# A change to a kernel

A Trainium2 kernel in raw Bass. Each change is traced through the code before it is run; then its result is given, and at the end why.

## The inputs

From the reference program:

~~~python
D_MODEL = 1024
BATCH = 1
SEQ = 256
DEPTH = 2
GRID_W = 64
CTX_LEN = 256
HEAD_DIM = 64
BLOCK = 128
WINDOW = 128
ROPE_BASE = 10000.0
NORM_EPS = 1e-6
NEG_INF = -1e30
N_BRANCH = 4
BRANCH_WIDTH = 256
RW_HEADS = 4
RW_WIDTH = RW_HEADS * HEAD_DIM
RW_DECAY_LORA = 64
RW_AAA_LORA = 64
RW_MV_LORA = 32
RW_GATE_LORA = 128
RW_GN_EPS = 64e-5
SW_HEADS = 4
SW_KV_HEADS = 2
MLA_HEADS = 4
MLA_NOPE = 64
MLA_ROPE = 32
MLA_V = 64
MLA_Q_RANK = 256
MLA_KV_RANK = 128
GA_HEADS = 4
GA_KV_HEADS = 2
D_FF = 3584
N_EXPERTS = 8
TOP_K = 2
D_FF_EXPERT = 3584
MOE_BLOCK = 128
IN_WIDTHS = (4 * RW_WIDTH,
             SW_HEADS * HEAD_DIM, SW_KV_HEADS * HEAD_DIM, SW_KV_HEADS * HEAD_DIM,
             MLA_Q_RANK, MLA_KV_RANK, MLA_ROPE,
             GA_HEADS * HEAD_DIM, GA_KV_HEADS * HEAD_DIM, GA_KV_HEADS * HEAD_DIM,
             N_BRANCH * D_MODEL)
kernel_name = 'hybrid_flow_backbone'
~~~

The reference program's inputs, by name, type and shape:

~~~text
x: float32 [1, 256, 1024]
c: float32 [1, 1024]
ctx: float32 [1, 256, 1024]
c_ctx: float32 [1024]
w_mod: float32 [2, 1024, 6144]
b_mod: float32 [2, 6144]
norm1: float32 [2, 1024]
norm2: float32 [2, 1024]
w_in: float32 [2, 1024, 6560]
w_branch: float32 [2, 4, 256, 1024]
w_out: float32 [2, 1024, 1024]
rw_mu: float32 [2, 2, 1024]
rw_w0: float32 [2, 2, 256]
rw_w1: float32 [2, 2, 256, 64]
rw_w2: float32 [2, 2, 64, 256]
rw_a0: float32 [2, 2, 256]
rw_a1: float32 [2, 2, 256, 64]
rw_a2: float32 [2, 2, 64, 256]
rw_v0: float32 [1, 256]
rw_v1: float32 [1, 256, 32]
rw_v2: float32 [1, 32, 256]
rw_g1: float32 [2, 256, 128]
rw_g2: float32 [2, 128, 256]
rw_k_k: float32 [2, 256]
rw_k_a: float32 [2, 256]
rw_r_k: float32 [2, 256]
rw_ln_w: float32 [2, 256]
rw_ln_b: float32 [2, 256]
sw_sink: float32 [2, 4]
mla_q_norm: float32 [2, 256]
mla_w_uq: float32 [2, 256, 384]
mla_kv_norm: float32 [2, 128]
mla_w_ukv: float32 [2, 128, 512]
ga_q_norm: float32 [2, 64]
ga_k_norm: float32 [2, 64]
ffn_w1: float32 [1, 1024, 3584]
ffn_w3: float32 [1, 1024, 3584]
ffn_w2: float32 [1, 3584, 1024]
moe_router: float32 [1, 1024, 8]
moe_w1: float32 [1, 8, 1024, 3584]
moe_w3: float32 [1, 8, 1024, 3584]
moe_w2: float32 [1, 8, 3584, 1024]
final_norm: float32 [1024]
~~~

## The kernel

This version passes the check below. Parts that the changes do not touch are left out, as marked.

~~~python
import numpy as np
import concourse.bass as bass
from concourse import mybir
from contextlib import ExitStack
P = 128
D = 1024
KD = D // P
CTX = 256
LAT = 256
TOK = CTX + LAT
DEPTH = 2
UW = 2048
UC = UW // KD
RING = 4
# ... lines 15 to 71 left out
NORM_MOD_COUNT = 5
EARLY_RING = 4
DENSE_UNITS = EARLY_RING + 2 * (MOD_UNITS - 2 * D // UC) + 2 * D // UC - NORM_MOD_COUNT + 2 * MIXER_UNITS + FFN_IN_UNITS + FFN_OUT_UNITS
EARLY_MODS = 2 * D // UC
EARLY_ORDER = [m for pair in range(EARLY_MODS // 2) for m in (pair, EARLY_MODS // 2 + pair)]
NORM_MODS = ([(1, EARLY_MODS + n) for n in range(3)], [(1, EARLY_MODS + 3 + n) for n in range(2)])
NORM_MOD_TILES = ((0, 4, 16), (30, 34))
assert NORM_MOD_COUNT == sum(len(mods) for mods in NORM_MODS)
ATTENTION_MODS = ([(0, m) for m in range(EARLY_MODS, MOD_UNITS)] + [(1, m) for m in range(EARLY_MODS)],
                  [(1, m) for m in range(EARLY_MODS + NORM_MOD_COUNT, MOD_UNITS)])
ATTENTION_IN = [EARLY_RING + PROJ_UNITS]
ATTENTION_IN.append(ATTENTION_IN[0] + len(ATTENTION_MODS[0]) + MERGE_UNITS + OUT_UNITS + FFN_IN_UNITS + FFN_OUT_UNITS
                    + PROJ_UNITS)
MOD_AT = {(0, m): n for n, m in enumerate(EARLY_ORDER[:EARLY_RING])}
# ... lines 86 to 99 left out
NORM_MOD_AT = DENSE_UNITS + EXPERTS * MOE_UNITS
EARLY_AT = NORM_MOD_AT + NORM_MOD_COUNT
ALL_UNITS = EARLY_AT + EARLY_MODS - EARLY_RING
# ... lines 103 to 147 left out
def backbone(nc, wstream, small, vecs, consts, router, xin, out, known):
# ... lines 149 to 151 left out
    with ctx:
# ... lines 153 to 158 left out
        ring = sb("ring", [P, RING, UW])
        high_at = nc.sbuf_base
        ring_at = high_at - 4 * RING * UW
# ... lines 162 to 194 left out
        unit_loaded = [sem(f"unit_loaded{i}") for i in range(RING)]
# ... lines 196 to 201 left out
        early_mod_loaded = [sem(f"early_mod_loaded{i}") for i in range(EARLY_MODS - EARLY_RING)]
# ... lines 203 to 298 left out
        wh = part("weights_high", [P, 4, HALF], high_at)
        ring_low = part("weights_low", [P, RING, UW], ring_at)
# ... lines 301 to 323 left out
        def early_room(i):
            return norm_mod_room(4 * i)
# ... lines 326 to 329 left out
        def slot_memory(s):
# ... lines 331 to 334 left out
            r = (DENSE_UNITS + s) % RING
            return (ring[:, r, :], ring_low[:, r, :]) if s < RING else (more[:, s - RING, :], more_low[:, s - RING, :])
# ... lines 337 to 365 left out
        chosen = order_room("chosen", [P, PASSES, EXPERTS], 160)
        chosen_of = order_room("chosen_of", [P, PASSES, EXPERTS], 272)
        halves_of = (T(10)[0:SMALL, :], T(11)[0:SMALL, :])
        gact = T(12).rearrange("p (a f) -> p a f", a=2)
        ghid = T(13).rearrange("p (a f) -> p a f", a=2)
        ys = part("y_rows_high", [P, D], tile_at(21))
        yl = part("y_rows_low", [P, D], tile_at(41))
        slot_gate = rs[:, 0:1]
        pm = T(23).rearrange("p (g t s) -> p g t s", g=2, t=2)
        ptg = part("slot_rows", [P, LAT], tile_at(24))
        gh2 = nc.alloc_sbuf_tensor_at("more_hidden", [P, FT, MORE], F32, offset=past_layers)
        gact2 = nc.alloc_sbuf_tensor_at("more_gact", [P, 2, 2, MORE], F32, offset=past_layers + 4 * FT * MORE)
        ptg2 = part("more_slot_rows", [P, LAT], past_layers + 4 * (FT + 4) * MORE)
        x2 = nc.alloc_sbuf_tensor_at("more_tokens", [P, KD, MORE], F32, offset=past_layers + 4 * ((FT + 4) * MORE + LAT))
        assert past_layers + 4 * ((FT + 4 + KD) * MORE + LAT) <= layers_at
        halves2 = nc.alloc_sbuf_tensor_at("more_halves", [P, 2, 2 * UC], F32, offset=state_at)
        ys2 = part("more_rows_high", [P, D // 2], hT_at)
        yl2 = part("more_rows_low", [P, D // 2], hT_at + 4 * (D // 2))
        slot_gate2 = rs[:, 1:2]
        pm2 = T(ROWS).rearrange("p (g t s) -> p g t s", g=2, t=2)
        more_products, more_scalars, more_vectors = sem("more_products"), sem("more_scalars"), sem("more_vectors")
        by_name.update({s.name: s for s in (more_products, more_scalars, more_vectors)})
        e_products, e_scalars, e_vectors = sem("e_products"), sem("e_scalars"), sem("e_vectors")
        moe_used = sem("moe_used")
        half_out, half_added = sem("half_out"), sem("half_added")
        by_name.update({s.name: s for s in (e_products, e_scalars, e_vectors, moe_used)})
        def per_pass(s):
            return MOE_UNITS if s is moe_used else book.known.get(("pass", s.name), 1)
        def in_pass(i, *step):
            name, value = book.known.get(step, ("e_products", 1))
            s = by_name[name]
            return s, (i + 1) * per_pass(s) + value
        BOUNDARY = [(name, b) for name in ("y kept", "gathered kept", "gathered low") for b in range(2)] + \
            [(name, q) for name in ("next high", "next low") for q in range(AHEAD - (name == "next low"))]
        def more_bank(p):
            return bank[(4, 0)[p] if p < 2 else 6 + p % 2]
        def is_small(i):
            return not isinstance(i, int) or i not in BIG_PASSES
        def small_turn(i):
            return PAIRS * (i - (sum(b < i for b in BIG_PASSES) if isinstance(i, int) else len(BIG_PASSES)))
        def pass_end(s, kind):
            mark = ("pass", s.name)
            assert book.known_next.get(mark, book.reached(s)) == book.reached(s), (mark, kind)
            book.known_next[mark] = book.reached(s)
            for step in BOUNDARY:
                name, value = book.marks.get((kind, *step), (None, 0))
                if name == s.name:
                    assert book.known_next.get(step, (name, value)) == (name, value), (step, kind)
                    book.known_next[step] = (name, value)
        block = ctx.enter_context(nc.Block())
        @block.sync
        def _(sp):
            sp.dma_start(vec[:], vecs).then_inc(vec_loaded, 16)
            for k in (0, KD // 2):
# ... lines 420 to 425 stand in the diff
                            LAYER_UNITS[0][DOWN_AT // 2] + RING: (1, done("w3", 0, FT - 1))}
            early_slots = {DENSE_UNITS - 3 * EARLY_SLOTS + 3 * s: s for s in range(EARLY_SLOTS)}
            for u in range(RING, DENSE_UNITS):
                if u in norm_mods_at:
                    part_, room_free = norm_mods_at[u]
                    sp.wait_ge(*room_free)
                    for i, t in enumerate(NORM_MOD_TILES[part_]):
                        sp.dma_start(norm_mod_room(t), wstream[NORM_MOD_AT + part_ * len(NORM_MODS[0]) + i])\
                            .then_inc(norm_mods_loaded, 16)
                if u in early_slots:
                    s = early_slots[u]
                    sp.wait_ge(*done("branch product", 1, 3))
                    sp.dma_start(moe_slot(0, s)[0], wstream[DENSE_UNITS + s]).then_inc(moe_loaded[s], 16)
                sp.wait_ge(unit_used, u - RING + 1)
# ... lines 440 to 448 stand in the diff
                    sp.dma_start(router_w[:], router).then_inc(router_loaded, 16)
            for s in range(EARLY_SLOTS, MOE_RING):
                if s < EARLY_SLOTS + RING:
                    sp.wait_ge(unit_used, DENSE_UNITS - RING + 1 + s - EARLY_SLOTS)
                else:
                    sp.wait_ge(*done("root", ("n2", 1)))
                sp.dma_start(moe_slot(0, s)[0], wstream[DENSE_UNITS + s]).then_inc(moe_loaded[s], 16)
            def first_unit(i):
                e = sp.value_load(over_i[0:1, bass.ds(i + 1, 1)], min_val=0, max_val=EXPERTS - 1)
                return sp.snap(e * MOE_UNITS + DENSE_UNITS)
            for i in range(EXPERTS):
                if i == 1:
                    sp.wait_ge(*done("over"))
                first = first_unit(i) if i else DENSE_UNITS
                for q in range(0 if i else MOE_RING, MOE_UNITS):
                    sp.wait_ge(moe_used, (i + 1) * MOE_UNITS + q - MOE_RING + 1)
                    sp.dma_start(moe_slot(i, q)[0], wstream[first + q]).then_inc(unit_landed(i, q)[0], 16)
            sp.wait_ge(*done("over again"))
            again = sp.value_load(over_i[0:1, 0:1], min_val=0, max_val=AGAIN)
            with sp.If(again > 0):
                sp.wait_ge(moe_used, (EXPERTS + 1) * MOE_UNITS)
                with sp.Fori(0, again) as j:
                    first = first_unit(j + EXPERTS)
                    for q in range(MOE_UNITS):
                        sp.wait_ge(moe_used, j * MOE_UNITS + ((EXPERTS + 1) * MOE_UNITS + q - AGAIN_RING + 1))
                        sp.dma_start(moe_slot(j, q)[0], wstream[first + q]).then_inc(again_loaded[q % AGAIN_RING], 16)
            for k in (0, KD // 2):
                sp.wait_ge(*done("final", k + KD // 2 - 1))
                sp.dma_start(out[:, k:k + KD // 2, :], hT[:, k:k + KD // 2, CTX:TOK]).then_inc(out_stored, 16)
            sp.wait_ge(out_stored, 32)
        @block.tensor
        def _(pe):
            def mm(o, lhsT, rhs, first=True, last=True):
                return nc.tensor.matmul(o, lhsT, rhs, start=first, stop=last)
            def unread(n, b, width=LAT):
                for _ in range(n):
                    mm(bank[b][:, 0:width], C("ones"), C("cos64", width) if width == LAT else C("ones", width))
            def three(o, left, right, first, last):
                mm(o, left[0], right[0], first, False)
                mm(o, left[0], right[1], False, False)
                return mm(o, left[1], right[0], False, last)
            half = [0]
            def next_half():
                j = half[0]
                half[0] += 1
                u, cols = half_at(j)
                pe.wait_ge(*done("weights low", j))
                return j, wh[:, j % 4, :], ring_low[:, u % RING, cols]
            def half_done(ins, j, *step):
                u, _ = half_at(j)
                ins.then_inc(*tick(unit_used if j % 2 else products, *step))
                book.same(step, ("used", j))
            def project(o, w, stage, l, cols, width=P):
                high, low = h_parts[stage]
                for k in range(KD):
                    pe.wait_ge(*done("h low", stage, l, k))
                    left = (w[0][:, k * P:k * P + width], w[1][:, k * P:k * P + width])
                    ins = three(o, left, (high[:, k, cols], low[:, k, cols]), k == 0, k == KD - 1)
                return ins
            def mod_row(l, m, b):
                u = MOD_AT[l, m]
                pe.wait_ge(unit_loaded[u % RING], 16 * (u // RING + 1))
                mod_row_of(ring[:, u % RING, :], b).then_inc(*tick(unit_used, "mod row product", l, m))
            def norm_mod_row(part_, i):
                (l, m), b = NORM_MODS[part_][i], norm_mods(part_)[1][i]
                pe.wait_ge(norm_mods_loaded, 16 * (len(NORM_MODS[0]) * (1 + part_) - part_))
                mod_row_of(norm_mod_room(NORM_MOD_TILES[part_][i]), b).then_inc(*tick(products, "mod row product", l, m))
            def norm_mod_turns(part_):
                for i, (l, m) in norm_mods(part_)[0]:
                    mod_turn(l, m, i, norm_mods(part_)[1][i])
            def mod_row_of(w, b):
                for k in range(KD):
                    for c in range(2):
                        g = 2 * (k % 2) + c
                        at = k * UC + c * P
                        ins = mm(bank[b][32 * g:32 * g + 32, 0:P], csil[:, k, :], w[:, at:at + P], k < 2, k >= KD - 2)
                return ins
            def mod_turn(l, m, half, b):
                pe.wait_ge(*done("mod row", l, m))
                mm(bank[b][:, UC:UC + 4], T(ROWS)[:, half * P:(half + 1) * P], C("sel", 4))\
                    .then_inc(*tick(products, "mod product", l, m))
            def early_row(n):
                m, b = EARLY_ORDER[n], early_banks(n)[0]
                if n < EARLY_RING:
                    mod_row(0, m, b)
                else:
                    pe.wait_ge(early_mod_loaded[n - EARLY_RING], 16)
                    mod_row_of(early_room(n - EARLY_RING), b).then_inc(*tick(products, "mod row product", 0, m))
            def early_turn(n):
                if n >= 2:
                    pe.wait_ge(*done("mod", 0, EARLY_ORDER[n - 2]))
                mod_turn(0, EARLY_ORDER[n], n % 2, early_banks(n)[1])
            def first_modulation():
                unread(30, 3, P)
                pe.wait_ge(*done("csil rest"))
                early_row(0)
                early_turn(0)
                early_row(1)
                mean_square_of_sum(("n1", 0), slice(0, TOK), 2)
                early_turn(1)
                early_row(2)
# ... lines 550 to 565 stand in the diff
                                           start=first and t == 0, stop=last, skip_group_check=True)
                return ins
            def mean_square_of_sum(tag, cols, b):
                pe.wait_ge(*done("square added", tag, KD - 2))
                token_sums(tag, cols, b, 0, True, False)
                pe.wait_ge(*done("square", tag, KD - 1))
                token_sums(tag, cols, b, KD - 1, False, True).then_inc(*tick(products, "mean square", tag))
            def spread_root(tag, cols, b):
                pe.wait_ge(*done("diagonal", tag))
                mm(bank[b][:, cols], C("ones"), T(NR[tag[0]])[:, cols]).then_inc(*tick(products, "root spread", tag))
            def project_two(o, stage, l, *steps, between=None):
                halves = [next_half() for _ in range(2)]
                high, low = h_parts[stage]
                for k in range(KD):
                    pe.wait_ge(*done("h low", stage, l, k))
                    at = slice(k * P, (k + 1) * P)
                    for b, (j, *w) in enumerate(halves):
                        ins = three(o[b][:], (w[0][:, at], w[1][:, at]), (high[:, k, :], low[:, k, :]), k == 0, k == KD - 1)
                        if k == KD - 1:
                            half_done(ins, j, *steps[b])
                    if between:
                        between(k)
            def rwkv_in(l):
                if l:
                    pe.wait_ge(*done("mod", *NORM_MODS[1][-1]))
                    project_two(bank[0:2], "rwkv", l, *(("f product", l, t) for t in IN_ORDER[0:2]))
                for i, t in enumerate(IN_ORDER):
                    if i >= 2:
                        j, *w = next_half()
                        if i >= 4:
                            pe.wait_ge(*done("f0", l, IN_ORDER[i - 4]))
                        half_done(project(bank[i % 4][:], w, "rwkv", l, slice(0, TOK)), j, "f product", l, t)
                    if i == 2:
                        inner(l)
                    if i == 3:
                        direction(l, 0)
                    if i == 4:
                        kk_sums(l)
                    if i == 5:
                        kk_spread(l)
                        gates_up(l)
                first_gram(l)
                second_decays(l)
            def inner(l):
                pe.wait_ge(small_loaded, 16 * (l + 1))
                pe.wait_ge(const_loaded, 32)
                for k in range(2):
                    pe.wait_ge(*done("shift", l, 6 + k))
                for n, name in enumerate(("w1", "a1", "g1") + (("v1",) if l else ())):
                    wid = 32 if name == "v1" else P
                    for k in range(2):
                        ins = mm(bank[4 + n][0:wid, :], S(name, k * wid, wid), T(Z_ + k), k == 0, k == 1)
                    ins.then_inc(*tick(products, "inner product", l, name))
            def direction(l, d):
                half_rows = slice(0, HD)
# ... lines 621 to 1097 left out
            def merge(l):
# ... lines 1099 to 1134 left out
                for t in range(2, KD):
# ... lines 1136 to 1139 left out
                    if l:
                        if t == 2:
                            pe.wait_ge(*done("router scaled"))
# ... lines 1143 to 1476 left out
        def _(act):
# ... lines 1478 to 1491 left out
            def squares(tag, cols, after, b=0, first_weights=None, begin=KD):
                f(nm[:, 3:4], V("eps"), ACT.Sqrt)
                for k in range(KD):
                    act.wait_ge(*done("residual", *after, k))
                    square(tag, k, cols)
                    if tag[0] == "n2" and k < KD // 2:
                        weights_high(LAYER_START[tag[1]] + OUT_AT + k + 5)
                    if k >= begin:
                        weights_high(first_weights + k - begin + 1)
# ... lines 1501 to 1503 left out
                if tag[0] == "n1":
                    weights_high(first_weights + 2)
# ... lines 1506 to 1509 left out
            def modulate(l, which, cols_of, stage=None, some=range(KD), between=None):
                for k in some:
                    act.wait_ge(*done("x scaled", (f"n{which}", l), k))
                    act.wait_ge(*done("gains", l, which - 1, k // 2))
                    act.wait_ge(*done("mod", l, EARLY_MODS // 2 + k // 2 if which == 1 else MOD_UNITS - 1))
                    for n, (cols, s) in enumerate(cols_of):
                        ins = f(hT[:, k, cols], hT[:, k, cols], ACT.Identity, scale=gain[:, l, which - 1, k, s:s + 1],
                                bias=modT[:, l, (which - 1) * 24 + k, s:s + 1])
                    ins.then_inc(*tick(scalars, "h", l, which, k))
                    if stage and k > some[0] + 1:
                        act.wait_ge(*done("h", l, which, k - 1))
                        h_high(stage, l, k - 1, slice(0, TOK))
                    if stage and k == some[0]:
                        act.wait_ge(*done("h", l, which, k))
                        h_high(stage, l, k, slice(0, TOK))
                        if between:
                            between()
                if stage and len(some) > 1:
                    act.wait_ge(*done("h", l, which, some[-1]))
                    h_high(stage, l, some[-1], slice(0, TOK))
            split = [0]
            def weights_high(upto):
                while split[0] < upto:
                    j = split[0]
                    split[0] += 1
                    u, cols = half_at(j)
                    act.wait_ge(unit_loaded[u % RING], 16 * (u // RING + 1))
                    if j >= 4:
                        act.wait_ge(*done("used", j - 4))
                    f(wh[:, j % 4, :], ring[:, u % RING, cols], ACT.Copy).then_inc(*tick(scalars, "weights high", j))
            act.wait_ge(vec_loaded, 16)
            f(csil[:, :, 0:2], V("c", 0, 16).rearrange("p (s k) -> p k s", s=2), ACT.Silu).then_inc(*tick(scalars, "silu c"))
            def mod_row(l, m, half, b):
                act.wait_ge(*done("mod row product", l, m))
                f(T(ROWS)[:, half * P:(half + 1) * P], bank[b][:, 0:P], ACT.Copy).then_inc(*tick(scalars, "mod row", l, m))
            def mod_bias(l, m, b):
                act.wait_ge(*done("mod product", l, m))
                for c in range(2):
                    ins = f(modT[:, l, 2 * m + c, :], bank[b][:, UC + 2 * c:UC + 2 * c + 2], ACT.Identity,
                            bias=V("b_mod", 48 * l + 2 * m + c))
                ins.then_inc(*tick(scalars, "mod", l, m))
            def take_norm_rows(part_, some):
                for i, (l, m) in norm_mods(part_)[0][some]:
                    mod_row(l, m, i, norm_mods(part_)[1][i])
            def take_norm_mods(part_):
                for i, (l, m) in norm_mods(part_)[0]:
                    mod_bias(l, m, norm_mods(part_)[1][i])
            both = [(slice(0, CTX), 1), (slice(CTX, TOK), 0)]
            f(nm[:, 3:4], V("eps"), ACT.Sqrt)
            act.wait_ge(x_loaded, 32)
            for k in range(KD):
                square(("n1", 0), k, slice(0, TOK))
            def early_row(n):
                if n >= 2:
                    act.wait_ge(*done("mod product", 0, EARLY_ORDER[n - 2]))
                mod_row(0, EARLY_ORDER[n], n % 2, early_banks(n)[0])
            def early_bias(n):
                mod_bias(0, EARLY_ORDER[n], early_banks(n)[1])
            early_row(0)
            early_bias(0)
            early_row(1)
# ... lines 1571 to 1582 stand in the diff
                if l == 1:
                    squares(("n1", l), slice(0, TOK), (0, 2), 3, at, KD - 1)
                    take_norm_rows(1, slice(0, 2))
                    modulate(l, 1, both, "rwkv", between=lambda: take_norm_mods(1))
                weights_high(at + 4)
                act.wait_ge(*done("shift weights", l))
                def inner():
                    for n, (name, func, dst) in enumerate((("w1", ACT.Tanh, TH_), ("a1", ACT.Copy, AH_),
                                                           ("g1", ACT.Sigmoid, GH_), ("v1", ACT.Copy, VH_))[:3 + l]):
                        act.wait_ge(*done("inner product", l, name))
                        wid = 32 if name == "v1" else P
                        f(T(dst)[0:wid, :], bank[4 + n][0:wid, :], func).then_inc(*tick(scalars, "inner", l, name))
                def decays(d):
                    for j in range(2):
                        act.wait_ge(*done("decay product", l, d, j))
                        f(X(d, LW_, j), bank[j if d else 4 + j][:], ACT.Sigmoid, bias=V("w0", l * 4 + d * 2 + j))\
                            .then_inc(*tick(scalars, "decay", l, d, j))
                def rates(d):
                    for j in range(2):
                        act.wait_ge(*done("rate product", l, d, j))
                        f(X(d, A_, j), bank[6 + j][:], ACT.Sigmoid, bias=V("a0", l * 4 + d * 2 + j))\
                            .then_inc(*tick(scalars, "rate read", l, d, j))
                def exps(d, j):
                    act.wait_ge(*done("sums", l, d, j))
                    excl, incl, inv = (((LW_, 1.0), (Q_, 1.0), (Q_, -1.0)) if d == 0 else
                                       ((Q_, -1.0), (LW_, -1.0), (LW_, 1.0)))
                    def by_chunk(i):
                        return X(d, i, j).rearrange("p (c t) -> p c t", c=NCH)
                    f(ar_of[d][:, j, :, 0, :], by_chunk(excl[0]), ACT.Exp, scale=excl[1])
                    f(ar_of[d][:, j, :, 1, :], by_chunk(incl[0]), ACT.Exp, scale=incl[1])
                    last_exps(d, j, inv)
                def last_exps(d, j, inv):
                    f(X(d, TMP_, j), X(d, inv[0], j), ACT.Exp, scale=inv[1]).then_inc(*tick(scalars, "exps", l, d, j))
                    if j:
                        f(edec[:, d], half[:, d], ACT.Exp).then_inc(*tick(scalars, "chunk decay", l, d))
                def second_exps(j, part_):
                    act.wait_ge(*done("sums", l, 1, j))
                    def by_chunk(i):
                        return X(1, i, j).rearrange("p (c t) -> p c t", c=NCH)
                    if part_ == 0:
                        f(ar_of[1][:, j, :, 0, :], by_chunk(Q_), ACT.Exp, scale=-1.0)
                    elif part_ == 1:
                        f(ar_of[1][:, j, :, 1, :], by_chunk(LW_), ACT.Exp, scale=-1.0)
                    else:
                        last_exps(1, j, (LW_, 1.0))
                def gates_up():
                    for j in range(2):
                        act.wait_ge(*done("g product", l, j))
                        f(T(G_ + j), bank[6 + j][:], ACT.Copy).then_inc(*tick(scalars, "g", l, j))
                    if l:
                        for j, tile in enumerate((GH_, VH_)):
                            act.wait_ge(*done("v product", l, j))
                            f(T(tile), bank[4 + j][:], ACT.Sigmoid, bias=V("v0", j)).then_inc(*tick(scalars, "v gate", l, j))
                for i, t in enumerate(IN_ORDER):
                    act.wait_ge(*done("f product", l, t))
# ... lines 1638 to 1641 left out
                    weights_high(min(at + i + 5, at + ATT_AT))
# ... lines 1643 to 1718 left out
                for n in range(8):
# ... lines 1720 to 1722 left out
                    if n in (5, 6):
                        weights_high(at + ATT_AT + 2 * n - 8)
# ... lines 1725 to 1736 left out
                weights_high(at + ATT_AT + 5)
                for j in range(2):
                    act.wait_ge(*done("y scaled", l, j))
                    f(T(Y_ + j)[:, cols], T(Y_ + j)[:, cols], ACT.Identity, scale=V("ln_w", 2 * l + j),
                      bias=V("ln_b", 2 * l + j)).then_inc(*tick(scalars, "y affine", l, j))
                weights_high(at + ATT_AT + 6)
                def taken(n):
# ... lines 1744 to 1747 left out
                    if n >= 2:
                        weights_high(at + min(ATT_AT + n + 5, GATE_AT))
# ... lines 1750 to 1825 left out
                for n in range(steps_of(l)):
# ... lines 1827 to 1841 left out
                    if GATE_AT < weights_due(l, n):
                        weights_high(at + min(weights_due(l, n), GATE_AT + 4))
# ... lines 1844 to 1850 left out
                for n in range(32):
# ... lines 1852 to 1858 left out
                    weights_high(at + GATE_AT + n // 8 * 10 + n % 8 + 5)
                for k in range(KD):
                    m_part(k)
                weights_high(at + OUT_AT + 4)
# ... lines 1863 to 1874 left out
                if l == 0:
                    weights_high(at + FFN_AT + 4)
# ... lines 1877 to 1879 left out
                    for t in range(FT):
# ... lines 1881 to 1884 left out
                        weights_high(at + FFN_AT + t // 2 * 4 + (5 if t % 2 == 0 else 8))
                        if t >= FT - 4:
                            hidden_high(t - FT + 4)
                    for k in range(FT):
                        weights_high(at + DOWN_AT + k + 1)
# ... lines 1890 to 2023 left out
        def _(dve):
# ... lines 2025 to 2034 left out
            def gains(l, which, pair=None):
                first, count = (0, KD) if pair is None else (2 * pair, 2)
                dve.wait_ge(*done("mod", l, (MOD_UNITS - 1 if which else EARLY_MODS - 1) if pair is None else
                                  EARLY_MODS // 2 + pair))
                sc = modT[:, l, 24 * which + 8 + first:24 * which + 8 + first + count, :]
                g = V(("norm1", "norm2")[which], KD * l + first, count).unsqueeze(2).to_broadcast([P, count, 2])
                step(vx.scalar_tensor_tensor(gain[:, l, which, first:first + count], sc, 1.0, g, ALU.add, ALU.mult),
                     "gains", l, which, first // 2)
                if pair is None:
                    for other in range(1, KD // 2):
                        book.same(("gains", l, which, 0), ("gains", l, which, other))
# ... lines 2046 to 2050 left out
                                      C("ident").unsqueeze(1).to_broadcast([P, n, P]),
                                      token_root[:, 0:n].unsqueeze(2).to_broadcast([P, n, P]), ALU.mult), "diagonal", tag)
            def logits():
                dve.wait_ge(*done("logits"))
                for t in range(2):
                    ins = vx.scalar_tensor_tensor(logit[:, t, :], bank[7][:, t * EXPERTS:(t + 1) * EXPERTS],
                                                  token_root[:, t:t + 1], shift_logit[:], ALU.mult, ALU.add)
                chain(ins)
            def pick_largest(n):
                pick = (pick1, pick2)[n]
                chain(vx.reduce_max(top[:, n, :], logit[:], AX.X))
                chain(vx.tensor_tensor(pick[:], logit[:], top[:, n, :].unsqueeze(2).to_broadcast([P, 2, 8]), ALU.is_equal))
            def count_equal(n):
                pick = (pick1, pick2)[n]
                for t in range(2):
                    ins = vx.tensor_tensor_scan(scan8[:, t, :], C("ones", 8), pick[:, t, :], 0.0, ALU.mult, ALU.add)
                chain(ins)
            def keep_first(n):
                pick = (pick1, pick2)[n]
                chain(vx.scalar_tensor_tensor(pick[:], scan8[:], 1.5, pick[:], ALU.is_lt, ALU.mult))
            def route_beside(k):
                if k == 1:
                    count_equal(0)
                if k == 2:
                    keep_first(0)
                    chain(vx.scalar_tensor_tensor(logit[:], pick1[:], NEG, logit[:], ALU.mult, ALU.add))
                if k == 3:
                    pick_largest(1)
                if k == 4:
                    count_equal(1)
                    keep_first(1)
                if k == 5:
                    step(vx.tensor_tensor(picked[:], pick1[:], pick2[:], ALU.add), "picks")
                    step(vx.tensor_tensor(topd[:], top[:, 1, :], top[:, 0, :], ALU.subtract), "top two")
            def early_row(n):
                m = EARLY_ORDER[n]
                dve.wait_ge(*done("mod row product", 0, m))
                if n >= 2:
                    dve.wait_ge(*done("mod product", 0, EARLY_ORDER[n - 2]))
                step(vx.tensor_copy(T(ROWS)[:, n % 2 * P:(n % 2 + 1) * P], bank[early_banks(n)[0]][:, 0:P]), "mod row", 0, m)
            def early_mod(n):
                m = EARLY_ORDER[n]
                dve.wait_ge(*done("mod product", 0, m))
                step(vx.tensor_tensor(modT[:, 0, 2 * m:2 * m + 2, :],
                                      bank[early_banks(n)[1]][:, UC:UC + 4].rearrange("p (c s) -> p c s", c=2),
                                      V("b_mod", 2 * m, 2).unsqueeze(2).to_broadcast([P, 2, 2]), ALU.add), "mod", 0, m)
            def first_scale():
                tag, cols = ("n1", 0), slice(0, TOK)
                def scaled(k):
                    step(vx.tensor_tensor(hT[:, k, cols], xT[:, k, cols], bank[2][:, cols], ALU.mult), "x scaled", tag, k)
                def low(k):
                    h_low("rwkv", 0, k, cols)
                for k in range(1, KD - 1):
                    add_square(tag, k, cols)
                dve.wait_ge(const_loaded, 16)
# ... lines 2106 to 2135 stand in the diff
                if tag == ("n2", 1):
                    vx.memset(pass_rank[:], -1.0)
                    vx.memset(pass_gate[:], 0.0)
                    vx.memset(ys[:, :].bitcast(F32), 0.0)
                diagonal(tag, cols)
                if beside:
                    beside()
                if tag == ("n2", 1):
                    logits()
                    pick_largest(0)
                scale = bank[{"n1": 3, "n2": 4}[tag[0]]]
                dve.wait_ge(*done("root spread", tag))
                for k in range(KD + 3 if stage else KD):
                    if stage and k == 2:
                        h_low(stage, l, 0, slice(0, TOK))
                    if stage and k >= 4:
                        h_low(stage, l, k - 3, slice(0, TOK))
                    if tag == ("n2", 1):
                        route_beside(k)
                    if k < KD:
                        step(vx.tensor_tensor(hT[:, k, cols], xT[:, k, cols], scale[:, cols], ALU.mult), "x scaled", tag, k)
                    if k == 0 and between:
                        between()
            split = [0]
            def weights_low(upto):
                while split[0] < upto:
                    j = split[0]
                    split[0] += 1
                    u, cols = half_at(j)
                    dve.wait_ge(*done("weights high", j))
                    step(vx.tensor_tensor(ring_low[:, u % RING, cols], ring[:, u % RING, cols],
                                          wh[:, j % 4, :].bitcast(F32), ALU.subtract), "weights low", j)
            def h_low(stage, l, k, cols):
                high, low = h_parts[stage]
                dve.wait_ge(*done("h high", stage, l, k))
                step(vx.tensor_tensor(low[:, k, cols], hT[:, k, cols], high[:, k, cols].bitcast(F32), ALU.subtract),
                     "h low", stage, l, k)
            def h_lows(stage, l, cols):
                for k in range(KD):
                    h_low(stage, l, k, cols)
            def shift_weights(l):
                chain(vx.tensor_tensor(mu0[:], V("mu", 16 * l, 8), V("mu", 16 * l + 8, 8), ALU.add))
                chain(vx.tensor_scalar(mu0[:], mu0[:], -1.0, 1.0, ALU.mult, ALU.add))
                step(vx.tensor_scalar(omka[:], V("k_a", 2 * l, 2), -1.0, 1.0, ALU.mult, ALU.add), "shift weights", l)
            def features(l):
                at = LAYER_START[l]
                weights_low(at + 4)
                for i, t in enumerate(IN_ORDER):
                    dve.wait_ge(*done("f0", l, t))
                    raw = T(RAW[i]).rearrange("p (s n) -> p s n", s=2)
                    o = T(R_ + t).rearrange("p (s n) -> p s n", s=2)
                    chain(vx.scalar_tensor_tensor(o[:, :, 1:], raw[:, :, :-1], V("mu", 16 * l + t), o[:, :, 1:],
                                                  ALU.mult, ALU.add))
                    step(vx.scalar_tensor_tensor(o[:, :, :-1], raw[:, :, 1:], V("mu", 16 * l + 8 + t), o[:, :, :-1],
                                                 ALU.mult, ALU.add), "shift", l, t)
# ... lines 2191 to 2406 left out
            def head_norm(l):
# ... lines 2408 to 2417 left out
                for j in range(2):
                    dve.wait_ge(*done("y root", l, j))
                    chain(vx.reciprocal(T(Q_ + j)[:, cols], T(Q_ + j)[:, cols]))
                    step(vx.tensor_tensor(T(Y_ + j)[:, cols], T(Y_ + j)[:, cols], T(Q_ + j)[:, cols], ALU.mult),
                         "y scaled", l, j)
# ... lines 2423 to 2514 left out
            def scaled_router():
# ... lines 2516 to 2519 left out
                step(vx.tensor_tensor(router_w[:], router_w[:], gain[:, 1, 1, :, 0:1].to_broadcast([P, KD, 32]), ALU.mult),
                     "router scaled")
# ... lines 2522 to 2584 left out
            for l in range(DEPTH):
# ... lines 2586 to 2588 left out
                else:
                    def beside_root():
                        gains(l, 0)
# ... lines 2592 to 2598 left out
                gains(l, 1)
# ... lines 2600 to 2753 left out
                def low(q):
                    if not wide or not AHEAD <= q < MOE_UNITS:
                        book.leave_out(e_vectors)
                        return
                    dve.wait_ge(*here("high", q))
                    if full:
                        dve.wait_ge(*done("more spent", q))
                    rest(i, q).then_inc(*tick(e_vectors, kind, "low", q))
# ... lines 2762 to 2886 left out
def layouts(x, ctx, c, c_ctx, w_mod, b_mod, norm1, norm2, w_in, w_branch, w_out, rw_mu, rw_w0, rw_w1, rw_w2,
# ... lines 2888 to 2934 left out
    for m in EARLY_ORDER[:EARLY_RING]:
# ... lines 2936 to 2958 left out
    for m in EARLY_ORDER[EARLY_RING:]:
# ... lines 2960 to 3047 left out
def kernel(**inputs):
# ... lines 3049 to 3051 left out
    arrays = {"wstream": stream, "small": small, "vecs": vecs, "consts": constants(), "router": router, "xin": xin}
# ... lines 3053 to 3062 left out
~~~

## The check

Each version is built for the chip and then run in the instruction-level simulator with its race detector on. The run must end, and the outputs must be finite and agree with the reference within bounds. A version can fail by a data race, a semaphore race, a deadlock, NaN or inf, wrong values, a read of memory that it has not written, or a refusal by the build. The simulator fills memory that was never written with NaN and refuses most reads of bytes that still belong to an earlier tile. The race detector takes semaphore waits and drains, with what follows from them, as order. Queue order serves between TensorE's matmuls and transposes, except in the row-tile case below; on another engine it does not order a compute instruction's write after an earlier compute instruction's read, whatever the distance. It also counts as data races, when nothing orders them, two engines on one PSUM bank and 32-partition quadrant, reads included; two matmuls from different row tiles of one tiling mode into one bank and quadrant; and two Pool instructions in which different Q7 cores both read or both write the same 16 partitions, the cores being counted from each operand's start partition. A wait on an engine's compute instruction covers its earlier compute instructions. Most reads of SBUF or PSUM bytes last written under another tensor's name are refused, padding included.

## Change 1, to the kernel above

~~~diff
--- before.py
+++ after.py
@@ -420,6 +420,9 @@
                 sp.dma_start(xT[:, k:k + KD // 2, :], xin[:, k:k + KD // 2, :]).then_inc(x_loaded, 16)
             for u in range(RING):
                 sp.dma_start(ring[:, u, :], wstream[u]).then_inc(unit_loaded[u], 16)
+                if u == EARLY_RING:
+                    for i in range(EARLY_MODS - EARLY_RING):
+                        sp.dma_start(early_room(i), wstream[EARLY_AT + i]).then_inc(early_mod_loaded[i], 16)
             scratch = {units[0] + u: l for l, units in enumerate(LAYER_UNITS) for u in (5, 6, 7)}
             assert all(u % RING for u in scratch)
             norm_mods_at = {LAYER_UNITS[0][OUT_AT // 2] + RING: (0, done("branch product", 0, 31)),
@@ -440,9 +443,6 @@
                 if u in scratch:
                     sp.wait_ge(*done("hats", scratch[u], 1, 1))
                 sp.dma_start(ring[:, u % RING, :], wstream[u]).then_inc(unit_loaded[u % RING], 16)
-                if u == RING:
-                    for i in range(EARLY_MODS - EARLY_RING):
-                        sp.dma_start(early_room(i), wstream[EARLY_AT + i]).then_inc(early_mod_loaded[i], 16)
                 if u == RING + 1:
                     sp.dma_start(cn[:, FIRST_CN:NCN], consts[:, FIRST_CN:NCN]).then_inc(const_loaded, 16)
                     sp.dma_start(sm[:], small[0]).then_inc(small_loaded, 16)
@@ -550,16 +550,18 @@
                 spread_root(("n1", 0), slice(0, TOK), 2)
                 early_turn(2)
                 early_row(3)
+                early_row(4)
                 early_turn(3)
-                early_row(4)
                 early_turn(4)
                 early_row(5)
+                early_turn(5)
+                early_row(6)
                 project_two(bank[0:2], "rwkv", 0, *(("f product", 0, t) for t in IN_ORDER[0:2]), between=early_steps)
             def early_steps(k):
-                if k in (0, 1, 2):
-                    early_turn(5 + k)
                 if k in (0, 1):
-                    early_row(6 + k)
+                    early_turn(6 + k)
+                if k == 0:
+                    early_row(7)
             def token_sums(tag, cols, b, k, first, last):
                 for t, at in token_blocks(cols):
                     ins = nc.tensor.matmul(bank[b][:, 2 * t:2 * t + 2], T(NSQ[tag[0]] + k)[:, at:at + P], C("ones", 2),
@@ -1571,12 +1573,12 @@
             rms_root(("n1", 0), slice(0, TOK), 2)
             early_bias(1)
             early_row(2)
+            weights_high(2)
             early_bias(2)
             modulate(0, 1, both, "rwkv", range(1))
             early_row(3)
             early_bias(3)
             modulate(0, 1, both, "rwkv", range(1, 2))
-            weights_high(2)
             modulate(0, 1, both, "rwkv", range(2, KD))
             for l in range(DEPTH):
                 at, end = LAYER_START[l], LAYER_END[l]
@@ -2106,30 +2108,32 @@
                 diagonal(tag, cols)
                 gains(0, 0, 0)
                 dve.wait_ge(*done("root spread", tag))
-                for k in range(4):
-                    scaled(k)
-                gains(0, 0, 1)
-                low(0)
-                low(1)
+                scaled(0)
+                scaled(1)
                 weights_low(1)
                 early_row(4)
+                low(0)
+                scaled(2)
+                gains(0, 0, 1)
+                early_mod(4)
+                early_row(5)
                 weights_low(2)
-                early_mod(4)
+                scaled(3)
+                early_mod(5)
+                early_row(6)
+                gains(0, 0, 2)
+                low(1)
                 scaled(4)
-                early_row(5)
-                scaled(5)
                 low(2)
-                early_mod(5)
-                gains(0, 0, 2)
-                low(3)
-                early_row(6)
-                scaled(6)
                 early_mod(6)
                 early_row(7)
-                scaled(7)
-                low(4)
+                scaled(5)
+                low(3)
                 early_mod(7)
                 gains(0, 0, 3)
+                scaled(6)
+                low(4)
+                scaled(7)
                 for k in range(5, KD):
                     low(k)
             def scale_x(tag, cols, l=None, stage=None, beside=None, between=None):
~~~

### Trace

1. Hunks in the diff's order.
 - SP, first ring loop: adds `if u == EARLY_RING:` around the loads of `early_room(i)` that increment `early_mod_loaded[i]`.
 - SP, dense loop: removes the block `if u == RING:` with the same loads.
 - PE, `first_modulation`: `early_row(4)` moves before `early_turn(3)`, and `early_turn(5)` and `early_row(6)` come before `project_two`. `early_steps` keeps turns 6 and 7 and row 7. It touches `early_banks(n)`, `T(ROWS)` and `products`.
 - ACT: `weights_high(2)` moves up before `early_bias(2)`. It touches `wh` slots 0 and 1, `ring` and `unit_loaded`.
 - DVE, `first_scale`: reorders `scaled`, `low`, `gains`, `weights_low`, `early_row` and `early_mod`.

2. Constants. `UW = 2048` and `KD = 8`, so `UC = 256`. `EARLY_MODS = 2 * D // UC` is 2048 // 256 = 8. `EARLY_RING = 4` and `RING = 4`. `EARLY_ORDER` is 0, 4, 1, 5, 2, 6, 3, 7. The rows beyond the ring are n = 4 to 7, and they use `early_room(0..3)` and `early_mod_loaded[0..3]`.

3. SP, first loop by hand. `for u in range(RING)` gives u = 0, 1, 2, 3.
 - u = 0: `ring[:, 0, :]` is loaded, `unit_loaded[0]` goes to 16, and 0 == 4 is false.
 - u = 1: slot 1 is loaded, and the test is false.
 - u = 2: slot 2 is loaded, and the test is false.
 - u = 3: slot 3 is loaded, and 3 == 4 is false.
 The loop ends. The new body never executes in Python, so none of its four `dma_start` instructions is emitted.

4. Does another place issue those loads? The removed block stood in `for u in range(RING, DENSE_UNITS)`, where the first trip has u = 4 and the test `u == RING` held once. After the change that loop issues the units themselves, the consts, small and router at u = 5, the norm mods (on `norm_mods_loaded`) and the early MoE slots (on `moe_loaded`). The printed remainder of the SP block is complete, and `EARLY_AT` appears in none of its other DMAs. Parts of the other engines' programs are left out. The printed diff moves the loads only within SP, and the hidden lines are unchanged by it. An additional hidden load would have doubled the original, which the printed lines give no sign of. The increments of `early_mod_loaded[0..3]` are gone.

5. Who waits on them? PE `early_row(n)` for n >= `EARLY_RING` runs `pe.wait_ge(early_mod_loaded[n - EARLY_RING], 16)`. For n = 4 that is `early_mod_loaded[0] >= 16`. The block was removed while its waits stayed.

6. PE up to that point. `early_row(0)` waits `unit_loaded[0] >= 16`, met by step 3, and ticks `unit_used` to 1. `early_row(1)`, `(2)` and `(3)` read units 1, 2 and 3 in the same way, since `MOD_AT` maps the first four of the order to 0..3. Turns 0 to 2 wait on rows made by ACT. Turn 2 also waits on `done("mod", 0, EARLY_ORDER[0])`, which is ACT's `early_bias(0)` and is issued before anything moved. After `early_row(3)` comes `early_row(4)`, and its wait for 16 meets a semaphore at 0. Nothing raises it, so PE stops there.

7. Could the moved ACT call stop the run even earlier? `weights_high(2)` handles j = 0 and 1, for which `j >= 4` is false, so only `unit_loaded` of the first layer unit is needed. The body of `half_at` is left out. If that unit is 4, it needs `unit_loaded[0] >= 32`. SP issues unit 4 after `unit_used >= 1`, which PE's `early_row(0)` supplies with no dependence on ACT's later work. That closes. ACT then goes on to `early_bias(2)`, waiting for the product of turn 2, which PE issues before `early_row(4)`.

8. ACT's `early_row(3)` needs the row product of n = 3 (issued) and the mod product of n = 1 (issued). `early_bias(3)` needs the product of turn 3, which PE issues only after the blocked `early_row(4)`. ACT therefore stops too.

9. DVE: `scaled(0)` and `scaled(1)` read `bank[2]` after the wait on the root spread. `weights_low(1)` waits for weights high 0, which ACT produces. `early_row(4)` then waits for the row product of n = 4, which PE never issues, so DVE stops. SP keeps waiting on `unit_used` in its dense loop and cannot reach the output store.

10. Would a race appear before the stop? The first new PE bank writes are those of `early_row(4)`, behind the dead wait. The body of `early_banks` is left out, so the bank reuse among rows 4, 5 and 6 cannot be judged, but none of those instructions runs. The reached moves are `weights_high(2)`, which writes fresh `wh` slots 0 and 1 after a wait on the loaded unit, and `weights_low(1)`, which reads slot 0 after `done("weights high", 0)`. DVE reads `bank[2]` after `root spread`. PE's reached matmuls after that spread are turn 2 and row 3, in the order and the banks of the unchanged code. None of these gives a new unordered pair.

11. Could missing data be read instead? `early_room(0)` would hold unwritten bytes, but the wait stands in front of that read, so NaN is not met first. The Trainium skill lists an unsatisfiable semaphore wait as a kind of hang, in "Debugging Trainium Hangs".

12. Weighing. The certain fault on every schedule is the guard `u == EARLY_RING` inside `range(RING)`, with both equal to 4: four loads vanish and PE waits for ever on `early_mod_loaded[0]`. The possible bank or `T(ROWS)` conflicts lie behind that wait. The forecast is a deadlock.

Verdict before the run: it deadlocks (chance of passing: 2 in 100).

### Result

The version deadlocked.

~~~text
DeadlockException: Deadlock detected!
simulate(): machine quiescent with 42 timeline(s) still parked — deadlock:
  core 0 I-124: parked on SemWait { wait: SyncWait { sync_type: semaphore, id: 122, ant_name: Some("unit_used"), wait_mode: sem_ge_imm, wait_value: Some(5), wait_reg: None }, receive_overhead_ns: 0 }
  core 0 I-20938: parked on SemWait { wait: SyncWait { sync_type: semaphore, id: 134, ant_name: Some("products"), wait_mode: sem_ge_imm, wait_value: Some(7), wait_reg: None }, receive_overhead_ns: 8 }
  core 0 I-25197: parked on SemWait { wait: SyncWait { sync_type: semaphore, id: 134, ant_name: Some("products"), wait_mode: sem_ge_imm, wait_value: Some(6), wait_reg: None }, receive_overhead_ns: 11 }
  core 0 I-29886: parked on SemWait { wait: SyncWait { sync_type: semaphore, id: 96, ant_name: Some("barrier_Pool_Activation_PE_DVE_SP_gather"), wait_mode: sem_ge_imm, wait_value: Some(4), wait_reg: None }, receive_overhead_ns: 8 }
  core 0 I-3521: parked on SemWait { wait: SyncWait { sync_type: semaphore, id: 130, ant_name: Some("early_mod_loaded0"), wait_mode: sem_ge_imm, wait_value: Some(16), wait_reg: None }, receive_overhead_ns: 29 }
[cut]
~~~

## Trying a fix

Step 3 found it: `if u == EARLY_RING:` is never true inside `range(RING)`. The message's `early_mod_loaded0` wait for 16 is PE's `early_row(4)`; `products` 6 and 7 are counts PE no longer reaches. The message is cut. The loads must follow the last ring load.

~~~diff
--- before.py
+++ after.py
@@ -421,5 +421,5 @@
             for u in range(RING):
                 sp.dma_start(ring[:, u, :], wstream[u]).then_inc(unit_loaded[u], 16)
-                if u == EARLY_RING:
+                if u == EARLY_RING - 1:
                     for i in range(EARLY_MODS - EARLY_RING):
                         sp.dma_start(early_room(i), wstream[EARLY_AT + i]).then_inc(early_mod_loaded[i], 16)
~~~

At u = 3 the test holds once, so four loads are issued and each `early_mod_loaded[i]` reaches 16. Followed by hand, the new orders of PE, ACT and DVE close without a cycle. The loads no longer follow a `unit_used` wait, but no printed line uses those tiles earlier. The main risk is `early_row(4)` before `early_turn(3)`: if the left-out `early_banks` needs the mod of n = 1 read first, a race shows. Alternating banks, likely here, would be safe. Chance of passing: 77 in 100.

The patched version passed the check.

The run confirms that the four loads are issued and that the PE, ACT and DVE orders close without a reported race; it was not run on a chip. The patch cures the fault and keeps the whole change. "must follow the last ring load" is too strong: any true trip issues them. The forecast rested on left-out lines: among others on `early_banks` in "Alternating banks, likely here", and on `norm_mod_room`, which decides the bytes that its claim about earlier uses concerns.

## Why change 1 failed

The deciding rule comes from the code: a wait needs an increment that is really issued. Before the change the guard `if u == RING:` stood in the dense loop, whose first trip has u = 4, so it held once and fed every `early_mod_loaded[i]`. The Trainium skill's "Debugging Trainium Hangs" names unsatisfiable semaphore waits as a cause of hangs, so a chip would hang as well.

The trace in hindsight. The forecast was right, by the real cause. Steps 3 to 6 decided it: the four trips by hand, the search of SP's other loads, and the wait on `early_mod_loaded[0]`. Steps 8 and 9 place ACT at turn 3's product and DVE at the n = 4 row, which the parked waits bear out. Step 4 took from the original's design that no hidden load exists; the parked semaphore settles that. Step 7 left the unit behind `half_at` open; DVE's wait for 6 lies past `weights_low(1)`, and ACT's wait for 7 past `weights_high(2)`, so that load did arrive, whichever unit it was. Step 10 left `early_banks` open for the new PE order; the patched version ran that order and the check found no race in it.

To carry over. When a guarded DMA block moves from one unrolled loop to another, evaluate the guard over the new loop's range and confirm that each semaphore still waited on gets enough issued increments for its waits.
